# A change to a kernel

A Trainium2 kernel in raw Bass. Each change is traced through the code before it is run; then its result is given, and at the end why.

## The inputs

From the reference program:

~~~python
D_MODEL = 1024
BATCH = 1
SEQ = 256
DEPTH = 2
N_HEADS = 16
HEAD_DIM = D_MODEL // N_HEADS
MOBA_BLOCK = 256
MOBA_TOPK = 3
Q_CHUNK = 32
ROPE_THETA = 10000.0
RWKV_HEAD = 64
RWKV_HEADS = D_MODEL // RWKV_HEAD
DECAY_LORA = 64
AAA_LORA = 64
GATE_LORA = 128
LNX_EPS = 64e-5
D_FF = ((8 * D_MODEL // 3 + 127) // 128) * 128
CONV_WIDTH = 3
N_MIXERS = 2
N_ATTN_LAYERS = (DEPTH + N_MIXERS - 1) // N_MIXERS
N_RWKV_LAYERS = DEPTH // N_MIXERS
RMS_EPS = 1e-6
_first_inputs = first_inputs
_narrow_inputs = first_inputs
CHUNK = 64
Q_BLOCK = 128
D_MIX = D_MODEL
LRU_WIDTH = D_MIX // 2
LRU_BLOCKS = 8
LRU_BLOCK_W = LRU_WIDTH // LRU_BLOCKS
CONV_W = 4
RG_C = 8.0
ATTN_WIDTH = D_MIX - LRU_WIDTH
DIFF_HEADS = 4
DIFF_VDIM = ATTN_WIDTH // DIFF_HEADS
DIFF_DH = DIFF_VDIM // 2
D_IN = 2 * LRU_WIDTH + 3 * ATTN_WIDTH
D_FF_2 = 3 * D_MODEL
N_EXPERTS = 8
TOP_K = 2
N_DENSE = (DEPTH + 1) // 2
N_MOE = DEPTH // 2
EPS = 1e-6
MAX_OFFSET_CHUNKS = 64
_drawn_inputs = setup_inputs
def setup_inputs(seed=0):
    out = dict(first_inputs(seed))
    for name, value in second_inputs(seed + 1).items():
        if name != "x":
            out[name + "_2"] = value
    return out
def setup_inputs(seed=0):
    import zlib
    import numpy as np
    out = dict(_drawn_inputs(seed))
    spreads = {}
    factors = {'ada_b_2': 8.0,
     'ln1_g_2': 8.0,
     'ln2_g_2': 8.0,
     'conv_b_2': 64.0,
     'gate_a_w_2': 64.0,
     'gate_a_b_2': 64.0,
     'gate_x_w_2': 48.984,
     'gate_x_b_2': 64.0,
     'lru_lambda_2': 63.072,
     'lam_q1_2': 8.0,
     'lam_k1_2': 8.0,
     'lam_q2_2': 8.0,
     'lam_k2_2': 8.0,
     'subln_g_2': 8.0,
     'moe_router_2': 3.509,
     'moe_w_gate_2': 3.381,
     'moe_w_up_2': 3.159,
     'moe_w_down_2': 3.151,
     'final_g_2': 8.39,
     'conv_w_2': 8.0}
    for name, (base, spread) in spreads.items():
        noise = np.random.default_rng([zlib.crc32(name.encode()), seed]).standard_normal(out[name].shape)
        drawn = base * np.exp(spread * noise) if base else spread * noise
        out[name] = __import__('jax').numpy.asarray(drawn.astype(out[name].dtype))
    for name, factor in factors.items():
        out[name] = (out[name] * factor).astype(out[name].dtype)
    return out
~~~

## The kernel

This version passes the check below. Parts that the changes do not touch are left out, as marked.

~~~python
from contextlib import ExitStack
import math
import numpy as np
import concourse.bass as bass
from concourse import mybir
F32 = mybir.dt.float32
F32R = mybir.dt.float32r
I32 = mybir.dt.int32
ALU = mybir.AluOpType
ACT = mybir.ActivationFunctionType
AX = mybir.AxisListType.X
P = 128
T = 256
TT = T // P
D = 1024
KT = D // P
# ... lines 17 to 20 left out
SPLITS = 3
# ... lines 22 to 25 left out
HEADS = 16
DH = 64
# ... lines 28 to 30 left out
def const_table():
    cols, at = [], 0
# ... lines 33 to 44 left out
    rot = np.zeros((P, P))
# ... lines 46 to 60 left out
    for lv in range(7):
        half = 1 << lv
# ... lines 63 to 72 left out
VECTORS = [
# ... lines 74 to 79 left out
_at = 0
for _name, _n in VECTORS:
    VROW[_name] = _at
    _at += _n
# ... lines 84 to 90 stand in the diff
            if j < pairs:
                order.append((names[0], (l,), 0, j))
                order.append((names[1], (l,), 0, j))
            if j:
                order.append((names[2], (l,), 1, j - 1))
    first = ("ffn_w_gate", "ffn_w_up", "ffn_w_down")
# ... lines 97 to 107 left out
def expert_order():
    order = []
# ... lines 110 to 116 left out
def dense_layout(inputs):
    order = dense_order()
    out = np.empty((len(order), P, BLK), np.float32)
    for n, (name, at, rows, c) in enumerate(order):
# ... lines 121 to 124 left out
def expert_layout(inputs):
    order = expert_order()
    out = np.empty((EXPERTS, len(order), P, BLK), np.float32)
    for j, (kind, c, half) in enumerate(order):
# ... lines 129 to 140 left out
def vector_layout(inputs):
    rows = np.concatenate([np.asarray(inputs[name]).reshape(-1, P) for name, n in VECTORS])
    return np.ascontiguousarray(rows.T)
class Steps:
    def __init__(self, sem):
        self.sem, self.n = sem, 0
    def mark(self, ins):
        ins.then_inc(self.sem, 1)
        self.n += 1
    def link(self, eng, ins):
        self.mark(ins)
        eng.wait_ge(self.sem, self.n)
    def wait(self, eng):
        eng.wait_ge(self.sem, self.n)
def build(nc, a, out):
    with ExitStack() as ctx:
        names = {}
        def sb(name, shape, dt=F32, stage=ctx):
            names[name] = names.get(name, 0) + 1
            if names[name] > 1:
                name = f"{name}_{names[name]}"
            return stage.enter_context(nc.sbuf_tensor(name, shape, dt))
        def sem(name):
            return ctx.enter_context(nc.semaphore(name))
        pb = [ctx.enter_context(nc.psum_tensor(f"bank{i}", [P, 512], F32)) for i in range(8)]
# ... lines 166 to 172 left out
        xn = sb("xn", [P, TT, D])
        AT = sb("AT", [P, KT, T])
        stat = sb("stat", [P, 64])
        def const(name, lo=0, n=None):
            at, width = CONST[name]
            return cst[:, at + lo:at + lo + (width if n is None else n)]
        def v(name, i=0, n=1):
            return vec[:, VROW[name] + i:VROW[name] + i + n]
# ... lines 181 to 183 left out
        used = sem("used")
        at_ready = [sem(f"at_ready{i}") for i in range(4)]
        at_hi = sem("at_hi")
        at_lo = sem("at_lo")
        setup_in = sem("setup_in")
        cst_in = sem("cst_in")
        cst_rest = sem("cst_rest")
# ... lines 191 to 195 left out
        dve_step = Steps(sem("dve_step"))
        act_step = Steps(sem("act_step"))
        pool_step = Steps(sem("pool_step"))
        ident = const("ident")
        first, ffn_plan = {}, {}
        moe_first = 0
        for (name, at, rows, c) in dense_order():
            first.setdefault((name, at), moe_first)
            moe_first += 1
        first = {"qkv": first["attn_w_qkv", (0,)], "wo": first["attn_w_o", (0,)], "rwkv_wo": first["rwkv_w_o", (0,)],
                 **{f"rkv{m}": first["rwkv_w_rkv", (0, m)] for m in range(3)},
                 **{f"win{l}": first["w_in_2", (l,)] for l in range(2)}, **{f"wout{l}": first["w_out_2", (l,)] for l in range(2)},
                 **{l: first["ffn_w_gate", (l,)] for l in range(2)}, 2: first["ffn_w_gate_2", (0,)]}
# ... lines 209 to 225 left out
        order = expert_order()
# ... lines 227 to 240 left out
        def feed(sp, upto=None):
            while issued[0] < min(goal[0] + RING if upto is None else upto, moe_first + RING):
                issue(sp, issued[0])
                issued[0] += 1
        goal = [0]
        def ahead(m):
            goal[0] = m
            assert m <= moe_first
        def round_to(act, m):
            while rounded[0] < min(goal[0], m):
                n = rounded[0]
                rounded[0] += 1
                act.wait_ge(arrived[n % RING], 16 * (n // RING + 1))
                if n >= SPLITS:
                    act.wait_ge(used, n - SPLITS + 1)
                nc.scalar.copy(split[0][:, n % SPLITS, :], ring[:, n % RING, :]).then_inc(hi_ready, 1)
        def rest_to(dve, m):
            while rested[0] < min(goal[0], m):
                n = rested[0]
                rested[0] += 1
                dve.wait_ge(hi_ready, n + 1)
                nc.vector.tensor_tensor(split[1][:, n % SPLITS, :], ring[:, n % RING, :],
                                        split[0][:, n % SPLITS, :].bitcast(F32), ALU.subtract).then_inc(taken, 1)
        def landed(pe, m):
            pe.wait_ge(taken, m + 1)
        splitting, skipped = [0], [0]
        def new_split():
            splitting[0] += 1
            return splitting[0] - 1
# ... lines 270 to 273 left out
        def at_rest(dve, k, c, src=None):
            dve.wait_ge(at_hi, 4 * k + c + 1)
            src = AT if src is None else src
            w = slice(2 * c, 2 * c + 2)
            nc.vector.tensor_tensor(acts[1][:, w, :], src[:, w, :], acts[0][:, w, :].bitcast(F32), ALU.subtract).then_inc(at_lo, 1)
        acts = [None, None]
# ... lines 280 to 287 left out
                    def _(sp):
                        sp.dma_start(gain[:], row.broadcast_to([P, D])).then_inc(gain_in, 16)
# ... lines 290 to 299 left out
                    def _(dve):
                        dve.wait_ge(gain_in, 16 * (1 if k < 5 else 2))
                        for t in range(TT):
                            dve.wait_ge(rooted, TT * k + t + 1)
                            dve_step.link(dve, nc.vector.reciprocal(stat[:, t:t + 1], stat[:, t:t + 1]))
                            nc.vector.scalar_tensor_tensor(resid[:, t, :], resid[:, t, :], stat[:, t:t + 1], gain[:],
                                                           ALU.mult, ALU.mult).then_inc(normed, 1)
# ... lines 307 to 315 left out
            def act(self, act):
                self.act_rows(act)
                self.act_columns(act)
# ... lines 319 to 387 left out
                def _(sp):
                    feed(sp)
                @block.scalar
                def _(act):
                    norm.act(act)
                @block.vector
                def _(dve):
                    norm.dve(dve)
                @block.tensor
                def _(pe):
                    norm.pe(pe)
            return norm.no
        def to_features(pe, m, bank, no=None):
# ... lines 401 to 422 left out
        def project(pe, m, c, count, src, tile=None):
# ... lines 424 to 437 left out
        def add_projected(dve, end, scale=None, scratch=None, joined=False):
# ... lines 439 to 469 left out
                def _(sp):
                    sp.dma_start(out[0].rearrange("(t p) d -> p t d", p=P), resid[:]).then_inc(stored, 16)
                    sp.wait_ge(stored, 16)
        cos2, sin2 = const("cos"), const("sin")
# ... lines 474 to 477 left out
        lams_in = sem("lams_in")
        angles = sem("angles")
# ... lines 480 to 488 left out
        kh = sb("kh", [P, 16, P], stage=rwkv)
        V = sb("Vr", [P, TT, D], stage=rwkv)
# ... lines 491 to 499 left out
        fl = sb("fl", [P, 4, T], stage=heads_stage)
# ... lines 501 to 504 left out
        with ExitStack() as stage:
# ... lines 506 to 510 left out
            with nc.Block() as block:
                @block.sync
                def _(sp):
# ... lines 514 to 518 left out
                    sp.dma_start(cst[:, ROPE:], a["consts"][:, ROPE:]).then_inc(cst_rest, 16)
                    feed(sp)
                @block.gpsimd
                def _(pool):
                    pool.dma_start(posb[:], a["positions_2"][0:1, :].broadcast_to([P, T])).then_inc(pos_in, 16)
                    pool.dma_start(posq[:], a["positions_2"][0].rearrange("(t p) -> p t", p=P), allow_slow_non_contiguous=True).then_inc(lams_in, 16)
                    for i, n in enumerate(("lam_q1_2", "lam_k1_2", "lam_q2_2", "lam_k2_2")):
                        pool.dma_start(lams[:, i, :, :].rearrange("p l d -> p (l d)"),
                                       a[n].rearrange("(a l) d -> a (l d)", a=1).broadcast_to([P, 2 * DH])).then_inc(lams_in, 16)
# ... lines 528 to 537 left out
                def _(pe):
                    pe.wait_ge(early_in, 16)
                    norm.pe(pe)
                @block.vector
                def _(dve):
                    L = lambda ins: dve_step.link(dve, ins)
                    ts, tt = nc.vector.tensor_scalar, nc.vector.tensor_tensor
# ... lines 545 to 557 left out
                    ts(fl[:, 0, :], fl[:, 0, :], PI, -PI, ALU.min, ALU.max).then_inc(angles, 1)
# ... lines 559 to 561 left out
                    norm.dve_columns(dve)
        QK = sb("QK", [P, 16, T], stage=heads_stage)
        Va = sb("V", [P, TT, D], stage=heads_stage)
        raw_ready = sem("raw_ready")
# ... lines 566 to 626 stand in the diff
                    sin = const("sin").rearrange("p (a t) -> p a t", a=1).broadcast_to([P, 2, T])
# ... lines 628 to 635 stand in the diff
                        L(nc.vector.tensor_copy(fl[:, 3, :], posb[:]))
                        for t in range(TT):
                            dve_step.mark(ts(seen[:, t, :], fl[:, 3, :], cq[:, t:t + 1], 1.0, ALU.is_le, ALU.subtract))
# ... lines 639 to 645 stand in the diff
                        for i in range(2):
                            ins = nc.vector.reduce_sum(dots[:, i, :], lams[:, 2 * i, :, :], AX)
                        ins.then_inc(two_ready, 1)
                        lam = v("lru_lambda_2", 0, 8)
                        L(ts(sp8[:, 0, :], lam, -1.0, None, ALU.mult))
                        L(tt(sp8[:, 1, :], sp8[:, 0, :], lam, ALU.min))
                        ts(sp8[:, 0, :], sp8[:, 0, :], 0.0, None, ALU.max).then_inc(two_ready, 1)
                    def softplus():
                        dve.wait_ge(two_exp, 1)
                        ts(sp8[:, 2, :], sp8[:, 1, :], 1.0, None, ALU.add).then_inc(two_ready, 1)
# ... lines 656 to 661 left out
                        L(tt(sp8[:, 5, :], sp8[:, 5, :], sp8[:, 3, :], ALU.mult))
                        L(tt(sp8[:, 5, :], sp8[:, 5, :], sp8[:, 4, :], ALU.add))
                        L(tt(sp8[:, 5, :], sp8[:, 5, :], sp8[:, 1, :], ALU.mult))
                        L(tt(sp8[:, 5, :], sp8[:, 5, :], sp8[:, 0, :], ALU.add))
                        dve_step.mark(ts(decay8[:], sp8[:, 5, :], -8.0, None, ALU.mult))
# ... lines 667 to 822 stand in the diff
        gate_copied = sem("gate_copied")
        gate_pads = sem("gate_pads")
        convolved = sem("convolved")
        silued = sem("silued")
# ... lines 827 to 842 left out
        def load_lora(sp):
            for dst, name in ((w1, "rwkv_w1"), (a1, "rwkv_a1"), (g1, "rwkv_g1")):
                sp.dma_start(dst, a[name][0].rearrange("(k p) n -> p k n", p=P)).then_inc(lora_in, 16)
            sp.dma_start(V[0:64, 0, :], a["rwkv_w2"][0]).then_inc(lora_in, 16)
            sp.dma_start(V[64:P, 0, :], a["rwkv_a2"][0]).then_inc(lora_in, 16)
            sp.dma_start(V[:, 1, :], a["rwkv_g2"][0]).then_inc(lora_in, 16)
        def ffn(name, no, then, conv=None, scale=None, finished=None, norm=None):
# ... lines 850 to 873 left out
                    def _(sp):
                        sp.dma_start(silu_c[:], a["c_2"].broadcast_to([P, D])).then_inc(c_in, 16)
                        if name == 0:
                            feed(sp, at["gate", 6])
                            load_lora(sp)
                        feed(sp)
                    @block.gpsimd
                    def _(pool):
                        for n in range(ab, ab + len(places)):
                            l, i = places[slots[n - ab]]
                            if n >= 2:
                                pool.wait_ge(ada_summed, n - 1)
                            pool.dma_start(ada[:, n % 2, :], a["ada"][l, i]).then_inc(ada_in[n % 2], 16)
# ... lines 887 to 1044 left out
        norm = Norm(2, lambda f: v("norm_mix", KT + f), then=first["rkv1"], look=SPLITS, parts=False, joined=True)
# ... lines 1046 to 1048 left out
        C = P
        KR = sb("KR", [P, 16, 2, C], stage=rwkv)
# ... lines 1051 to 1064 left out
            mix = sb("mix", [P, 2, KT, T], stage=stage)
# ... lines 1066 to 1124 left out
        exps = sem("exps")
# ... lines 1126 to 1128 left out
        with ExitStack() as stage:
            mix = sb("mix", [P, 2, KT, T], stage=stage)
# ... lines 1131 to 1140 left out
            with nc.Block() as block:
                @block.sync
                def _(sp):
                    feed(sp)
# ... lines 1145 to 1257 left out
                def _(act):
                    for c in range(4):
                        at_round(act, numbers[0], c, mix[:, 0])
                    for q in range(12):
# ... lines 1262 to 1273 left out
                        if q == 4:
                            act.wait_ge(rkv_read, 4)
                            act.wait_ge(at_ready[3], numbers[2] + 1 - skipped[0])
                            for f in range(KT):
                                ins = nc.scalar.activation(rn[:, 2 * f:2 * f + 2, :], kh[:, 2 * f:2 * f + 2, :], ACT.Square,
                                                           scale=v("rwkv_k_k", f))
# ... lines 1280 to 1283 left out
                        if q == 7:
                            act.wait_ge(decays, 1)
                            act.wait_ge(at_lo, 4 * numbers[2] + 4)
                            nc.scalar.activation(E1, Ls, ACT.Exp, scale=CD).then_inc(exps, 1)
                            nc.scalar.activation(Lp, Lp, ACT.Exp, scale=CD).then_inc(exps, 1)
                            nc.scalar.activation(fac[:], fac[:], ACT.Exp, scale=CD).then_inc(exps, 1)
                            act.wait_ge(exps, 1)
                            nc.scalar.activation(Ls, Ls, ACT.Exp, scale=-CD).then_inc(exps, 1)
# ... lines 1292 to 1303 left out
        with ExitStack() as stage:
# ... lines 1305 to 1307 left out
            X, XT = (AT[:, 4 * i:4 * i + 4, :].rearrange("p k t -> p (k t)").rearrange("p (g h c) -> p g h c", g=2, h=4)
# ... lines 1309 to 1315 left out
            with nc.Block() as block:
                def heads(d, g):
                    return [(par, i, 4 * d + 2 * g + i) for par in range(2) for i in range(2)]
                @block.tensor
                def _(pe):
                    for r, (c, d) in enumerate(rounds):
                        for g in range(2):
                            if r:
# ... lines 1324 to 1334 stand in the diff
                        for lv in range(7):
                            at = 7 * r + lv
                            for g in range(2):
                                pe.wait_ge(level_in, 2 * at + g + 1)
# ... lines 1339 to 1356 left out
                        for g in range(2):
                            pe.wait_ge(x_new, 2 * (7 * r + 6) + g + 1)
                            for par, i, f in heads(d, g):
                                h = 2 * f + par
                                o = pb[2 * g + par][:, i * DH:(i + 1) * DH]
                                rows = slice(DH * par, DH * par + DH)
# ... lines 1363 to 1381 left out
                        for g in range(2):
                            pe.wait_ge(u_copied, 2 * r + g + 1)
                            for par, i, f in heads(d, g):
                                h, j = 2 * f + par, 2 * par + i
                                o = pb[2 * g + par][:, i * DH:(i + 1) * DH]
                                rows = slice(DH * par, DH * par + DH)
# ... lines 1388 to 1497 left out
                def _(sp):
                    sp.dma_start(lw[:], a["rwkv_lnx_w"][0:1, :].broadcast_to([P, D])).then_inc(lnx_in, 16)
                    sp.dma_start(lb[:], a["rwkv_lnx_b"][0:1, :].broadcast_to([P, D])).then_inc(lnx_in, 16)
                    feed(sp)
# ... lines 1502 to 1554 left out
        no = norm_turn(3, lambda f: v("norm_ffn", KT + f), then=ffn_plan[1]["gate", 0], look=2)
# ... lines 1556 to 1568 left out
        d_scored, d_masked, d_maxed, d_exped, d_mixed = (sem("d_" + n) for n in ("scored", "masked", "maxed", "exped", "mixed"))
        d_turned, d_copied, d_out, d_read = (sem("d_" + n) for n in ("turned", "copied", "out", "read"))
        o_sq, o_var, o_root, o_norm, o_turned = (sem("o_" + n) for n in ("sq", "var", "root", "norm", "turned"))
        def mixer(l, no, then, norm):
# ... lines 1573 to 1575 left out
            with ExitStack() as stage:
# ... lines 1577 to 1589 left out
                with nc.Block() as block:
                    @block.sync
                    def _(sp):
                        feed(sp)
# ... lines 1594 to 1618 left out
                                nc.tensor.matmul(pb[4 + b % 2][:], const("rot"), raw[:, b % 2, :], start=True,
                                                 stop=True).then_inc(rot2, 1)
# ... lines 1621 to 1673 left out
                    def _(dve):
# ... lines 1675 to 1727 left out
                        for c in range(2):
                            w = slice(2 * c, 2 * c + 2)
                            nc.vector.tensor_tensor(AT[:, w, :], xc[:, w, :], yr[:, w, :], ALU.mult).then_inc(at_ready[c], 1)
                        rest_to(dve, n1 + 3)
                lru.close()
                S = sb(f"S{l}", [P, 2, 2, 2 * T], stage=stage)
                st = sb(f"st{l}", [P, 4, 2, 3, TT], stage=stage)
                Pd = sb(f"Pd{l}", [P, 2, 2 * T], stage=stage)
                PT = sb(f"PT{l}", [P, 2, 2 * T], stage=stage)
# ... lines 1737 to 1740 left out
                sc = DH ** -0.5
                ahead(then + 2)
                norm = norm()
                with nc.Block() as block:
                    @block.tensor
                    def _(pe):
# ... lines 1747 to 1758 stand in the diff
                                pe.wait_ge(d_copied, 4 * l + h - 1)
                            for t in range(TT):
                                for kt in range(2):
                                    ins = nc.tensor.transpose(pb[4 + h % 2][:, kt * T + t * P:kt * T + (t + 1) * P],
                                                              Pd[:, h % 2, t * T + kt * P:t * T + (kt + 1) * P], ident)
# ... lines 1764 to 1787 left out
                        for c in range(4):
                            pe.wait_ge(at_lo, 4 * own + c + 1)
# ... lines 1790 to 1792 left out
                    def _(sp):
                        feed(sp)
                    @block.vector
                    def _(dve):
                        def first_half(h):
                            for c in range(2):
                                dve.wait_ge(d_scored, 8 * l + 2 * h + c + 1)
# ... lines 1800 to 1806 left out
                        def second_half(h):
# ... lines 1808 to 1882 left out
        no = norm_turn(5, gain_of(0, 0), shift(0, 0), turns=4, then=first["win0"])
        no = mixer(0, no, ffn_plan[2]["gate", 0], lambda: Norm(6, gain_of(0, 1), shift(0, 1), turns=5,
                                                               then=ffn_plan[2]["gate", 0], look=2, joined=True))
        make_gates(1)
        norm = Norm(7, gain_of(1, 0), shift(1, 0), turns=6, then=first["win1"], look=2, joined=True)
# ... lines 1888 to 1920 left out
                def _(sp):
                    sp.dma_start(router[:], a["moe_router_2"][0].rearrange("(k p) n -> p k n", p=P)).then_inc(router_in, 16)
                @block.gpsimd
                def _(pool):
                    pool.memset(yacc[:], 0.0).then_inc(m_y, 4)
# ... lines 1926 to 1935 left out
                    nc.tensor.matmul(pb[1][:, 0:E], const("before"), sel[:, 0, :], start=True, stop=True)
                    nc.tensor.matmul(pb[1][:, E:2 * E], const("before"), sel[:, 1, :], start=True, stop=False)
# ... lines 1938 to 1941 left out
                def _(act):
                    for j in range(SPLITS):
                        moe_hi(act, 0, j)
                    act.wait_ge(r_top, 1)
                    nc.scalar.activation(m[:, 4, :], m[:, 4, :], ACT.Exp).then_inc(r_exp, 1)
# ... lines 1947 to 2231 left out
                def _(pool):
                    for z in oe:
                        pool.memset(z[:].bitcast(F32), 0.0).then_inc(m_oe, 1)
                    pool.memset(ST[:].bitcast(F32), 0.0).then_inc(m_st, 1)
# ... lines 2236 to 2241 left out
                def _(pe):
                    gather(pe, 0)
                    pe.wait_ge(m_st, 1)
                    all_passes(pe, pe_pass)
                @block.scalar
                def _(act):
                    act_gathered(act, 0)
                    all_passes(act, act_pass)
                @block.vector
                def _(dve):
                    select(dve, 0, 0, False)
                    keep_gate(dve, 0, None)
                    dve_gathered(dve, 0)
                    all_passes(dve, dve_pass)
            with nc.Block() as block:
                @block.vector
                def _(dve):
                    for t in range(TT):
                        dve_step.mark(nc.vector.tensor_tensor(yacc[:, t, :], yacc[:, t, :], gates[1][:, 1, :], ALU.mult))
                    dve_step.wait(dve)
                    nc.vector.tensor_tensor(resid[:], resid[:], yacc[:], ALU.add)
# ... lines 2263 to 2267 left out
def kernel(**inputs):
# ... lines 2269 to 2274 left out
    for name, x in {**{name: inputs[name] for name in PLAIN}, **packed}.items():
        x = np.ascontiguousarray(x)
        arrays[f"in_{name}"] = x
        args[name] = nc.dram_tensor(f"in_{name}", x.shape, mybir.dt.from_np(x.dtype), kind="ExternalInput").ap()
# ... lines 2279 to 2281 left out
~~~

## The check

Each version is built for the chip and then run in the instruction-level simulator with its race detector on. The run must end, and the outputs must be finite and agree with the reference within bounds. A version can fail by a data race, a semaphore race, a deadlock, NaN or inf, wrong values, a read of memory that it has not written, or a refusal by the build. The simulator fills memory that was never written with NaN and refuses most reads of bytes that still belong to an earlier tile.

## Change 1, to the kernel above

~~~diff
--- before.py
+++ after.py
@@ -84,7 +84,7 @@
 VCOLS = _at
 GATE_PAIRS = (F1 // 256, F1 // 256, F2 // 256)
 def dense_order():
-    order = [("attn_w_qkv", (0,), 0, c) for c in range(12)]
+    order = [("attn_w_qkv", (0,), 0, c) for c in (0, 4, 1, 5, 2, 6, 3, 7, 8, 9, 10, 11)]
     order += [("attn_w_o", (0,), 1, c) for c in range(4)]
     def ffn(names, l, pairs):
         for j in range(pairs + 1):
@@ -566,61 +566,161 @@
         rot_done = sem("rot_done")
         qk_done = sem("qk_done")
         v_done = sem("v_done")
+        scored = sem("scored")
+        masked = sem("masked")
+        maxed = sem("maxed")
+        exped = sem("exped")
+        weighted = sem("weighted")
+        p_turned = sem("p_turned")
+        p_copied = sem("p_copied")
+        head_out = sem("head_out")
+        out_copied = sem("out_copied")
+        out_read = sem("out_read")
         with ExitStack() as stage:
-            raw = sb("raw", [P, 2, 2 * T], stage=stage)
-            rc = sb("rc", [P, 2, 2 * T], stage=stage)
-            rs = sb("rs", [P, 2, 2 * T], stage=stage)
+            PTS = 6
+            raw, rs = (AT[:, 4 * i:4 * i + 4, :].rearrange("p k t -> p (k t)").rearrange("p (b n) -> p b n", b=2) for i in range(2))
+            S = xn[:].rearrange("p a b -> p (a b)")[:, 0:1536].rearrange("p (b i n) -> p b i n", b=2, i=2)
+            own_PT = sb("PT", [P, 2, 2, 384], stage=stage)
+            kh_flat, V_flat = kh[:].rearrange("p a t -> p (a t)"), V[:].rearrange("p a t -> p (a t)")
+            PT = [z[:, 768 * i:768 * i + 768].rearrange("p (i n) -> p i n", i=2) for z in (kh_flat, V_flat) for i in range(2)]
+            PT += [own_PT[:, i] for i in range(2)]
+            st = sb("st", [P, 8, 2, 6], stage=stage)
+            heads = [sb(n, [P, KT, T], F32R, stage) for n in ("heads_hi", "heads_lo")]
+            sc = DH ** -0.5
+            spans = ((0, P), (P, 384))
             n0 = first["qkv"]
-            ahead(n0 + 12)
+            n1 = first["wo"]
+            after = ffn_plan[0]["gate", 0]
+            ahead(after + 2)
+            mine = new_split()
+            skipped[0] += 1
+            norm = Norm(1, lambda f: v("norm_ffn", f), then=after, look=2, joined=True)
+            pairs_at = {9: (0, 1), 10: (2, 3), 11: (4, 5)}
             with nc.Block() as block:
                 @block.sync
                 def _(sp):
                     feed(sp)
                 @block.tensor
                 def _(pe):
+                    def score(p):
+                        pe.wait_ge(qk_done, 2 * (p // 2) + 2)
+                        if p:
+                            pe.wait_ge(masked, p)
+                        for lo, hi, keys in ((0, P, P), (P, 384, T)):
+                            for i in range(2):
+                                rows = slice(DH * i, DH * i + DH)
+                                queries = slice(0, P) if lo == 0 else slice(P, T)
+                                ins = nc.tensor.matmul(pb[4 + i][:, lo:hi], QK[rows, p, queries], QK[rows, 8 + p, 0:keys],
+                                                       start=True, stop=True)
+                        ins.then_inc(scored, 1)
+                    def turn(p):
+                        pe.wait_ge(weighted, p + 1)
+                        for i in range(2):
+                            if p:
+                                pe.wait_ge(p_copied, 2 * (p - 1) + i + 1)
+                            for at in (0, P, 2 * P):
+                                ins = nc.tensor.transpose(pb[1 + i][:, at:at + P], S[:, p % 2, i, at:at + P], ident)
+                            ins.then_inc(p_turned, 1)
+                    def mix(p):
+                        pe.wait_ge(p_copied, 2 * p + 2)
+                        pe.wait_ge(v_done, p // 2 + 1)
+                        if p >= 2 and p % 2 == 0:
+                            pe.wait_ge(out_read, p // 2)
+                        elif p >= 2:
+                            pe.wait_ge(at_lo, 4 * mine + p // 2)
+                        at = p % 2 * T
+                        for half, (cols, probs) in enumerate(((slice(at, at + T), slice(0, T)), (slice(at + P, at + T), slice(T, T + P)))):
+                            for i in range(2):
+                                h = 2 * p + i
+                                ins = nc.tensor.matmul(pb[3][DH * i:DH * i + DH, cols], Va[:, half, h * DH:(h + 1) * DH],
+                                                       PT[p % PTS][:, i, probs], start=(half == 0), stop=(half == 1))
+                        ins.then_inc(head_out, 1)
                     pe.wait_ge(cst_in, 16)
                     for i in range(12):
-                        bank = pb[i % 3]
-                        if i >= 3:
-                            if i - 3 < 8:
-                                pe.wait_ge(raw_ready, i - 2)
-                            else:
-                                pe.wait_ge(v_done, i - 3 - 8 + 1)
+                        bank = pb[0 if i % 2 else 7]
+                        if 2 <= i < 10:
+                            pe.wait_ge(raw_ready, i - 1)
+                        elif i >= 10:
+                            pe.wait_ge(v_done, i - 9)
                         if i < 8:
                             to_features(pe, n0 + i, bank, None if i else no)
                         else:
                             to_tokens(pe, n0 + i, bank)
                         if 1 <= i <= 8:
-                            b = i - 1
-                            pe.wait_ge(raw_ready, b + 1)
-                            if b >= 2:
-                                pe.wait_ge(qk_done, b - 1)
-                            nc.tensor.matmul(pb[4 + b % 2][:], const("rot"), raw[:, b % 2, :], start=True,
+                            pe.wait_ge(raw_ready, i)
+                            if i >= 2:
+                                pe.wait_ge(qk_done, i - 1)
+                            nc.tensor.matmul(pb[6][:], const("rot"), raw[:, (i - 1) % 2, :], start=True,
                                              stop=True).then_inc(rot_done, 1)
+                        if 3 <= i <= 10:
+                            score(i - 3)
+                        if i >= 4:
+                            turn(i - 4)
+                        for p in pairs_at.get(i, ()):
+                            mix(p)
+                    for c in range(4):
+                        pe.wait_ge(at_lo, 4 * mine + c + 1)
+                        project(pe, n1 + c, c, 4, heads)
+                        if c == 0:
+                            mix(6)
+                            mix(7)
+                    norm.pe(pe)
                 @block.scalar
                 def _(act):
-                    for b in range(8):
-                        round_to(act, n0 + b + 3)
-                        act.wait_ge(used, n0 + b + 1)
-                        if b >= 2:
-                            act.wait_ge(qk_done, b - 1)
-                        nc.scalar.copy(raw[:, b % 2, :], pb[b % 3][:]).then_inc(raw_ready, 1)
-                    for b in range(4):
-                        round_to(act, n0 + 8 + b + 3)
-                        act.wait_ge(used, n0 + 8 + b + 1)
-                        nc.scalar.copy(Va[:, :, b * 256:(b + 1) * 256],
-                                       pb[(8 + b) % 3][:].rearrange("p (t n) -> p t n", t=2)).then_inc(v_done, 1)
-                        if b == 1:
-                            act.wait_ge(angles, 1)
-                            act.wait_ge(qk_done, 8)
-                            nc.scalar.activation(sin2, fl[:, 0, :], ACT.Sin)
-                            nc.scalar.activation(cos2, fl[:, 2, :], ACT.Sin).then_inc(angles, 1)
-                        if b == 2:
+                    def exps(p):
+                        act.wait_ge(maxed, p + 1)
+                        for i in range(2):
+                            for t, (lo, hi) in enumerate(spans):
+                                nc.scalar.activation(S[:, p % 2, i, lo:hi], S[:, p % 2, i, lo:hi], ACT.Exp, scale=sc,
+                                                     bias=st[:, p, i, t:t + 1], accum_out=st[:, p, i, 2 + t:3 + t]).then_inc(exped, 1)
+                    def copies(p):
+                        if p >= PTS:
+                            act.wait_ge(head_out, p - PTS + 1)
+                        for i in range(2):
+                            act.wait_ge(p_turned, 2 * p + i + 1)
+                            nc.scalar.copy(PT[p % PTS][:, i, :], pb[1 + i][:, 0:384]).then_inc(p_copied, 1)
+                    def outs(p):
+                        act.wait_ge(head_out, p + 1)
+                        ins = nc.scalar.copy(heads[0][:, p, :], pb[3][:, p % 2 * T:p % 2 * T + T])
+                        if p % 2:
+                            ins.then_inc(at_hi, 1)
+                        else:
+                            ins.then_inc(out_copied, 1)
+                    for i in range(12):
+                        round_to(act, n0 + i + 3)
+                        if 0 <= i - 4 <= 7:
+                            exps(i - 4)
+                        if i >= 5:
+                            copies(i - 5)
+                        for p in pairs_at.get(i - 1, ()):
+                            outs(p)
+                        if i == 1:
                             act.wait_ge(two_ready, 2)
                             nc.scalar.activation(sp8[:, 1, :], sp8[:, 1, :], ACT.Exp).then_inc(two_exp, 1)
                             nc.scalar.activation(dots[:], dots[:], ACT.Exp).then_inc(two_exp, 1)
+                        if i == 2:
                             act.wait_ge(two_ready, 3)
                             nc.scalar.activation(sp8[:, 5, :], sp8[:, 2, :], ACT.Ln).then_inc(two_exp, 1)
+                        act.wait_ge(used, n0 + i + 1)
+                        bank = pb[0 if i % 2 else 7]
+                        if i < 8:
+                            if i >= 2:
+                                act.wait_ge(qk_done, i - 1)
+                            nc.scalar.copy(raw[:, i % 2, :], bank[:]).then_inc(raw_ready, 1)
+                        else:
+                            b = i - 8
+                            nc.scalar.copy(Va[:, :, b * 256:(b + 1) * 256],
+                                           bank[:].rearrange("p (t n) -> p t n", t=2)).then_inc(v_done, 1)
+                    copies(7)
+                    for p in (4, 5, 6, 7):
+                        outs(p)
+                    round_to(act, n1 + 4)
+                    act.wait_ge(angles, 1)
+                    act.wait_ge(qk_done, 8)
+                    nc.scalar.activation(sin2, fl[:, 0, :], ACT.Sin)
+                    nc.scalar.activation(cos2, fl[:, 2, :], ACT.Sin)
+                    round_to(act, after + 2)
+                    norm.act(act)
                 @block.vector
                 def _(dve):
                     cos = const("cos").rearrange("p (a t) -> p a t", a=1).broadcast_to([P, 2, T])
@@ -628,8 +728,6 @@
                     L = lambda ins: dve_step.link(dve, ins)
                     ts, tt = nc.vector.tensor_scalar, nc.vector.tensor_tensor
                     def visible():
-                        dve.wait_ge(lams_in, 80)
-                        dve.wait_ge(angles, 2)
                         dve_step.mark(ts(posq[:], posq[:], 6, None, ALU.arith_shift_right))
                         L(ts(posb[:], posb[:], 6, None, ALU.arith_shift_right))
                         dve_step.mark(nc.vector.tensor_copy(cq[:], posq[:]))
@@ -639,7 +737,6 @@
                         dve_step.wait(dve)
                         dve_step.mark(ts(seen[:], seen[:], BIG, None, ALU.mult))
                     def products():
-                        dve.wait_ge(lams_in, 80)
                         for i in range(2):
                             dve_step.mark(tt(lams[:, 2 * i, :, :], lams[:, 2 * i, :, :], lams[:, 2 * i + 1, :, :], ALU.mult))
                         dve_step.wait(dve)
@@ -667,156 +764,74 @@
                         for l in range(2):
                             L(tt(nlam[:, l:l + 1], dots[:, 1, l:l + 1], dots[:, 0, l:l + 1], ALU.subtract))
                             L(ts(nlam[:, l:l + 1], nlam[:, l:l + 1], -lam0[l], None, ALU.add))
+                    def rope(b):
+                        three = lambda z: z.rearrange("p (f t) -> p f t", f=2)
+                        c = b // 2 + 4 * (b % 2)
+                        qk = QK[:, 2 * c:2 * c + 2, :]
+                        dve.wait_ge(raw_ready, b + 1)
+                        dve_step.mark(tt(qk, three(raw[:, b % 2, :]), cos, ALU.mult))
+                        dve.wait_ge(rot_done, b + 1)
+                        L(tt(three(rs[:, b % 2, :]), three(pb[6][:]), sin, ALU.mult))
+                        tt(qk, qk, three(rs[:, b % 2, :]), ALU.add).then_inc(qk_done, 1)
+                    def first_half(p):
+                        dve.wait_ge(scored, p + 1)
+                        if p >= 2:
+                            dve.wait_ge(p_turned, 2 * (p - 1))
+                        for t, (lo, hi) in enumerate(spans):
+                            for i in range(2):
+                                ins = nc.vector.tensor_tensor_reduce(out=S[:, p % 2, i, lo:hi], in0=pb[4 + i][:, lo:hi],
+                                                                     in1=const("causal", lo, hi - lo), scale=1.0, scalar=-3.0e38,
+                                                                     op0=ALU.add, op1=ALU.max, accum_out=st[:, p, i, t:t + 1])
+                                if t == 1 and i == 1:
+                                    ins.then_inc(masked, 1)
+                                else:
+                                    dve_step.mark(ins)
+                        dve.wait_ge(masked, p + 1)
+                        ts(st[:, p, :, 0:2], st[:, p, :, 0:2], -sc, None, ALU.mult).then_inc(maxed, 1)
+                    def second_half(p):
+                        dve.wait_ge(exped, 4 * (p + 1))
+                        L(nc.vector.reciprocal(st[:, p, :, 4:6], st[:, p, :, 2:4]))
+                        for i in range(2):
+                            for t, (lo, hi) in enumerate(spans):
+                                ins = ts(S[:, p % 2, i, lo:hi], S[:, p % 2, i, lo:hi], st[:, p, i, 4 + t:5 + t], None, ALU.mult)
+                                if i == 1 and t == 1:
+                                    ins.then_inc(weighted, 1)
+                                else:
+                                    dve_step.mark(ins)
+                    def low_part(p):
+                        if p % 2:
+                            dve.wait_ge(at_hi, 4 * mine + p // 2 + 1)
+                        else:
+                            dve.wait_ge(out_copied, p // 2 + 1)
+                        ins = tt(heads[1][:, p, :], pb[3][:, p % 2 * T:p % 2 * T + T], heads[0][:, p, :].bitcast(F32), ALU.subtract)
+                        if p % 2:
+                            ins.then_inc(at_lo, 1)
+                        else:
+                            ins.then_inc(out_read, 1)
                     dve.wait_ge(cst_in, 16)
-                    for b in range(8):
-                        three = lambda z: z.rearrange("p (f t) -> p f t", f=2)
-                        rest_to(dve, n0 + b + 3)
-                        dve.wait_ge(raw_ready, b + 1)
-                        dve_step.mark(nc.vector.tensor_tensor(three(rc[:, b % 2, :]), three(raw[:, b % 2, :]), cos, ALU.mult))
-                        dve.wait_ge(rot_done, b + 1)
-                        dve_step.link(dve, nc.vector.tensor_tensor(three(rs[:, b % 2, :]), three(pb[4 + b % 2][:]), sin, ALU.mult))
-                        nc.vector.tensor_tensor(QK[:, 2 * b:2 * b + 2, :].rearrange("p f t -> p (f t)"), rc[:, b % 2, :],
-                                                rs[:, b % 2, :], ALU.add).then_inc(qk_done, 1)
-                    rest_to(dve, n0 + 11)
-                    products()
-                    rest_to(dve, n0 + 12)
-                    visible()
-                    softplus()
-                    dve.wait_ge(cst_rest, 16)
-        scored = sem("scored")
-        masked = sem("masked")
-        maxed = sem("maxed")
-        exped = sem("exped")
-        weighted = sem("weighted")
-        p_turned = sem("p_turned")
-        p_copied = sem("p_copied")
-        head_out = sem("head_out")
-        out_copied = sem("out_copied")
-        with ExitStack() as stage:
-            S = sb("S", [P, 2, 384], stage=stage)
-            Pr = sb("Pr", [P, 2, 384], stage=stage)
-            PT = sb("PT", [P, 2, 384], stage=stage)
-            st = sb("st", [P, HEADS, 6], stage=stage)
-            sc = DH ** -0.5
-            n0 = first["wo"]
-            ahead(n0 + 3)
-            no = new_split()
-            skipped[0] += 1
-            with nc.Block() as block:
-                @block.sync
-                def _(sp):
-                    feed(sp)
-                @block.tensor
-                def _(pe):
-                    def score(h):
-                        if h >= 2:
-                            pe.wait_ge(masked, h - 1)
-                        lo, f = DH * (h % 2), h // 2
-                        q, kk = QK[lo:lo + DH, f, :], QK[lo:lo + DH, 8 + f, :]
-                        bank = pb[h % 2]
-                        nc.tensor.matmul(bank[:, 0:P], q[:, 0:P], kk[:, 0:P], start=True, stop=True)
-                        nc.tensor.matmul(bank[:, P:384], q[:, P:T], kk[:, :], start=True, stop=True).then_inc(scored, 1)
-                    def turn(h):
-                        pe.wait_ge(weighted, h + 1)
-                        if h >= 2:
-                            pe.wait_ge(p_copied, h - 1)
-                        bank = pb[2 + h % 2]
-                        for i in range(3):
-                            at = [0, P, 2 * P][i]
-                            ins = nc.tensor.transpose(bank[:, at:at + P], Pr[:, h % 2, [0, P, 2 * P][i]:[0, P, 2 * P][i] + P], ident)
-                        ins.then_inc(p_turned, 1)
-                    def mix(h):
-                        pe.wait_ge(p_copied, h + 1)
-                        if h >= 4 and h % 2 == 0:
-                            pe.wait_ge(out_copied, h // 2 - 1)
-                        lo, pt = DH * (h % 2), PT[:, h % 2, :]
-                        o = pb[4 + h // 2 % 2][lo:lo + DH, 0:T]
-                        nc.tensor.matmul(o, Va[:, 0, h * DH:(h + 1) * DH], pt[:, 0:T], start=True, stop=False)
-                        nc.tensor.matmul(o[:, P:T], Va[:, 1, h * DH:(h + 1) * DH], pt[:, T:T + P], start=False,
-                                         stop=True).then_inc(head_out, 1)
-                    for i in range(HEADS + 2):
-                        if i < HEADS:
-                            score(i)
-                        if 1 <= i <= HEADS:
-                            turn(i - 1)
-                        if i >= 2:
-                            mix(i - 2)
-                @block.vector
-                def _(dve):
-                    def first_half(h):
-                        dve.wait_ge(scored, h + 1)
-                        if h >= 2:
-                            dve.wait_ge(exped, 2 * (h - 1))
-                        nc.vector.tensor_tensor(S[:, h % 2, :], pb[h % 2][:, 0:384], const("causal"), ALU.add).then_inc(masked, 1)
-                        dve.wait_ge(masked, h + 1)
-                        dve_step.mark(nc.vector.reduce_max(st[:, h, 0:1], S[:, h % 2, 0:P], AX))
-                        dve_step.link(dve, nc.vector.reduce_max(st[:, h, 1:2], S[:, h % 2, P:384], AX))
-                        nc.vector.tensor_scalar(st[:, h, 0:2], st[:, h, 0:2], -sc, None, ALU.mult).then_inc(maxed, 1)
-                    def second_half(h):
-                        dve.wait_ge(exped, 2 * (h + 1))
-                        dve_step.link(dve, nc.vector.reciprocal(st[:, h, 4:6], st[:, h, 2:4]))
-                        if h >= 2:
-                            dve.wait_ge(p_turned, h - 1)
-                        dve_step.mark(nc.vector.tensor_scalar(Pr[:, h % 2, 0:P], S[:, h % 2, 0:P], st[:, h, 4:5], None, ALU.mult))
-                        nc.vector.tensor_scalar(Pr[:, h % 2, P:384], S[:, h % 2, P:384], st[:, h, 5:6], None,
-                                                ALU.mult).then_inc(weighted, 1)
-                    for h in range(HEADS + 1):
-                        if h in (2, 4, 6):
-                            rest_to(dve, n0 + h // 2)
-                        if h >= 1:
-                            second_half(h - 1)
-                        if h < HEADS:
-                            if h >= 2:
-                                dve.wait_ge(weighted, h - 1)
-                            first_half(h)
-                @block.scalar
-                def _(act):
-                    def copies(h):
-                        act.wait_ge(p_turned, h + 1)
-                        if h >= 2:
-                            act.wait_ge(head_out, h - 1)
-                        nc.scalar.copy(PT[:, h % 2, :], pb[2 + h % 2][:, 0:384]).then_inc(p_copied, 1)
-                    def outs(f):
-                        act.wait_ge(head_out, 2 * f + 2)
-                        nc.scalar.copy(AT[:, f, :], pb[4 + f % 2][:, 0:T]).then_inc(out_copied, 1)
-                        if f % 2:
-                            act.wait_ge(out_copied, f + 1)
-                            nc.scalar.copy(acts[0][:, f - 1:f + 1, :], AT[:, f - 1:f + 1, :]).then_inc(at_hi, 1)
-                    for i in range(HEADS + 3):
-                        if i in (0, 2, 4):
-                            round_to(act, n0 + i // 2 + 1)
-                        if i < HEADS:
-                            act.wait_ge(maxed, i + 1)
-                            for t, (lo, hi) in enumerate(((0, P), (P, 384))):
-                                nc.scalar.activation(S[:, i % 2, lo:hi], S[:, i % 2, lo:hi], ACT.Exp, scale=sc,
-                                                     bias=st[:, i, t:t + 1], accum_out=st[:, i, 2 + t:3 + t]).then_inc(exped, 1)
-                        if 1 <= i <= HEADS:
-                            copies(i - 1)
-                        if i >= 3 and i % 2 == 1:
-                            outs((i - 3) // 2)
-            after = ffn_plan[0]["gate", 0]
-            ahead(after + 2)
-            norm = Norm(1, lambda f: v("norm_ffn", f), then=after, look=2, joined=True)
-            with nc.Block() as block:
-                @block.sync
-                def _(sp):
-                    feed(sp)
-                @block.scalar
-                def _(act):
-                    round_to(act, after + 2)
-                    norm.act(act)
-                @block.tensor
-                def _(pe):
-                    for c in range(4):
-                        pe.wait_ge(at_lo, 4 * no + c + 1)
-                        project(pe, n0 + c, c, 4, acts)
-                    norm.pe(pe)
-                @block.vector
-                def _(dve):
-                    for c in range(4):
-                        at_rest(dve, no, c)
+                    for i in range(12):
+                        if i == 4:
+                            dve.wait_ge(cst_rest, 16)
+                        if 0 <= i - 4 <= 7:
+                            first_half(i - 4)
+                        rest_to(dve, n0 + i + 3)
+                        if i == 0:
+                            dve.wait_ge(lams_in, 80)
+                            products()
+                        if 0 <= i - 2 <= 7:
+                            rope(i - 2)
+                        if i == 1:
+                            visible()
+                        if i == 2:
+                            softplus()
+                        if 0 <= i - 4 <= 7:
+                            second_half(i - 4)
+                        for p in pairs_at.get(i - 1, ()):
+                            low_part(p)
+                    for p in (4, 5, 6, 7):
+                        low_part(p)
                     rest_to(dve, after + 2)
-                    add_projected(dve, n0 + 4, joined=True)
+                    add_projected(dve, n1 + 4, joined=True)
                     norm.dve(dve)
         heads_stage.close()
         ffn_no = norm.no
@@ -1324,11 +1339,14 @@
                                 pe.wait_ge(o_copied, 2 * (r - 1) + 2)
                                 if c == 0 or r == 2:
                                     pe.wait_ge(s_copied, 2 * min(r, 2))
-                            for j, (par, i, f) in enumerate(heads(d, g)):
+                            for par, i, f in [(par, i, 4 * d + 2 * g + i) for i in range(2) for par in range(2)]:
                                 rows = slice(DH * par, DH * par + DH)
                                 both = KR[rows, 2 * f + c, :, :].rearrange("p a t -> p (a t)")
                                 nc.tensor.matmul(pb[4 * g + par][:, i * 256:(i + 1) * 256], bet[rows, 2 * f + c, :], both,
                                                  start=True, stop=True)
+                            for par, i, f in [(par, i, 4 * d + 2 * g + i) for i in range(2) for par in range(2)]:
+                                rows = slice(DH * par, DH * par + DH)
+                                both = KR[rows, 2 * f + c, :, :].rearrange("p a t -> p (a t)")
                                 ins = nc.tensor.matmul(pb[4 * g + 2 + par][:, i * 256:(i + 1) * 256], kh[rows, 2 * f + c, :],
                                                        both, start=True, stop=True)
                             ins.then_inc(pairs_done, 1)
@@ -1747,12 +1765,13 @@
                         def score(h):
                             if h >= 2:
                                 pe.wait_ge(d_masked, 8 * l + 2 * (h - 1))
-                            for c in range(2):
-                                rows = slice(DH * c, DH * c + DH)
-                                for t in range(TT):
+                            for t in range(TT):
+                                for c in range(2):
+                                    rows = slice(DH * c, DH * c + DH)
                                     ins = nc.tensor.matmul(pb[2 * (h % 2) + c][:, t * T:(t + 1) * T],
                                                            QK[rows, h, t * P:(t + 1) * P], QK[rows, 4 + h, :], start=True, stop=True)
-                                ins.then_inc(d_scored, 1)
+                                    if t == TT - 1:
+                                        ins.then_inc(d_scored, 1)
                         def turn(h):
                             pe.wait_ge(d_mixed, 4 * l + h + 1)
                             if h >= 2:
~~~

### Trace

1. Hunks in order.
- `dense_order`: the qkv blocks are stored as 0,4,1,5,2,6,3,7,8..11.
- Attention: two stages become one block. `raw`/`rs` alias `AT`, `S` aliases `xn`, and four `PT` slots alias `kh` and `V`. `own_PT` and `heads` are new, and `st` is reshaped. Banks: 0/7 projection, 1/2 transposes, 3 head output, 4/5 scores, 6 rotation. Semaphores `scored` through `out_read`, `at_hi`, `at_lo`.
- `visible`/`products`: waits on `lams_in` and `angles` are removed or moved.
- New DVE helpers `rope`, `low_part`; `first_half`, `second_half` are rewritten per pair.
- RWKV pair matmuls and mixer `score`: loop order only.

2. Does the permuted order reach the right features? `c = b // 2 + 4 * (b % 2)` gives 0,4,1,5,2,6,3,7 for b=0..7, equal to the stored order. Pair p needs q block p//2 and k block 4+p//2, which are b=2(p//2) and the next. `qk_done, 2 * (p // 2) + 2` is 2 for p=0,1 and 8 for p=6,7. The indices agree.

3. Projection banks. i=2 rewrites bank 7 after `raw_ready` 1 (copy of i=0). i=9 rewrites bank 0 after `raw_ready` 8 (copy of i=7). i=10 rewrites bank 7 after `v_done` 1 (copy of i=8), and i=11 waits for 2. Bank 6: the rotation at i=2 waits for `qk_done` 1, so rope(0) has read it. `raw` slot 0 is rewritten at ACT i=2 after `qk_done` 1. These are closed.

4. Could the joined loops deadlock?
- Trip 4: PE at i=3 gives scored 1; DVE first_half(0) gives maxed 1; ACT exps(0) gives exped 4; DVE second_half(0) gives weighted 1; PE turn(0) at i=4 proceeds. ACT's earlier `round_to(n0+7)` needs used n0+4, met by the projection of PE trip 3.
- Trip 5: PE score(2) needs qk_done 4 from rope(3) at DVE trip 5, whose rot_done 4 comes from PE trip 4.
- Trip 9: score(6) needs qk_done 8 from rope(7), DVE trip 9.
- Tail: the loops split chunks through n0+13, so n1 and n1+1 are ready. Project c=0 needs one `at_lo`. mix(6) needs out_read 3 from low_part(4), and mix(7) needs low_part(5). outs(6) then follows.

No cycle is visible.

5. Softmax data. `S[p%2]` is rewritten after `p_turned` 2(p-1): for p=2 that is 2, both transposes of pair 0. Scores are rewritten after `masked` p. The scale step waits for the last of four reductions. DVE is strict FIFO, and `masked, p+1` names the final one, so the earlier three have passed before it. `exped` 4(p+1) counts all four exps. Copies(6) reuses PT slot 0 after head_out 1. This part holds.

6. Is `tensor_tensor_reduce` legal here? It takes one PSUM input (bank 4+i) and one SBUF input (`causal`), and writes fp32 to SBUF. The limit of one PSUM tensor input is kept. DVE waits for `cst_rest` 16 at i=4, before first_half(0), so the mask is loaded.

7. Removed waits. `visible` lost `lams_in` 80, but `products()` runs at i=0 behind `dve.wait_ge(lams_in, 80)`, and 16 + 4·16 = 80 includes `posq`. The dropped `angles` 2 guarded nothing printed: `visible` writes `fl[:, 3, :]`, while ACT reads planes 0 and 2. ACT's table overwrite still waits for `qk_done` 8. Softplus: two_ready 2 at DVE i=0, two_exp 2 at ACT i=1, two_ready 3 at DVE i=2, then Ln. No circle.

8. Aliases. The `AT` and `xn` readers of the preceding norm sit in the previous block. `kh` and `V` hold 2048 words per partition, and 1536 are used. Their other users in this interval are not printed. The space total cannot be formed.

9. Accumulation in bank 3. mix(p) writes `pb[3][DH*i:DH*i+DH, cols]` with cols at 0 for even p and 256 for odd. Half 0 sets start and half 1 accumulates. i=0 and i=1 are in different quadrants. mix(1)'s start clears bits over the bank, but mix(0) has finished accumulating, and bits are not data. Values survive.

10. Are the accesses of bank 3 by different engines separated? The columns are disjoint, yet all lie in one 2 KiB bank, and both parities use all four quadrants.
- PE trip 9 issues mix(0), then mix(1). For p=1 neither `p >= 2` branch applies, so only `p_copied` 4 and `v_done` 1 are awaited.
- ACT trip 10 runs outs(0) after `act.wait_ge(head_out, 1)`, met by mix(0) alone. exps(6) and copies(5) before it need score(6) and turn(5), both issued ahead of mix(0). Nothing puts outs(0) after mix(1).

11. Does a later pair have the missing order? mix(2) waits for `out_read` 1, the end of low_part(0). low_part(1) comes next on DVE and reads `pb[3][:, 256:512]`, waiting only for at_hi 4*mine+1. mix(2) writes `pb[3][:, 0:256]` without waiting for low_part(1); only mix(3) waits for `at_lo` 4*mine+1. So the PE write and the DVE read are released at about the same moment, in the same bank and quadrants. The pattern returns for mix(4) against low_part(3). mix(6) is likewise released by low_part(4), just before low_part(5).

12. A second pairing: ACT runs outs(0) then outs(1). The first raises out_copied 1 and releases low_part(0), which reads bank 3 while ACT reads bank 3 for outs(1). The Trainium skill's PSUM page says two engines on one bank × quadrant collide whatever the columns, reads against reads included, and that guarding must be by bank, not address. The old code alternated banks 4 and 5 and held the next write to a bank behind `out_copied`.

13. Remaining places. The RWKV reorder gives each matmul its own operands and a later `pairs_done`. In mixer `score`, c=0 signals at t=1, after both writes to its bank. The banks used by `project` are left out, so its overlap with bank 3 is open.

14. Weighing. Indices, handshakes and deadlock order hold on the printed lines. The fault found is bank 3 being shared by halves: mix(1) against outs(0) is possible, and mix(2) against low_part(1) and outs(1) against low_part(0) are likely on almost any schedule. The forecast is a PSUM bank conflict, reported as a data race. The doubt is whether the detector looks at whole banks or only at bytes, since by bytes every access is ordered.

Verdict before the run: it fails with a data race (chance of passing: 40 in 100).

### Result

The version failed with a data race.

~~~text
PsumBankConflict: PSUM bank conflict (core 0): Activation READ(bank3) and the earlier PE WRITE(bank3) both use PSUM bank 3, partitions 0-31, and nothing orders them: the earlier instruction is PE instruction #575 and engine Activation is only synchronized with PE instructions through #572.
Prior Instruction I-864 :  PE Matmult out=[dt.float32@bank3_set+384:[[512, 64], [1, 128]]] in=[dt.float32@kh_set+1024:[[2048, 128], [1, 128]], dt.float32@V_set+1152:[[2048, 128], [1, 64]]] start_tensor_calc=False stop_tensor_calc=True tile_size=(128, 64) tile_position=(0, 0) 
Current Instruction I-1277 : ACT TensorCopy wait:S[head_out]>=1 out=[dt.float32r@heads_hi_set:[[2048, 128], [1, 256]]] in=[dt.float32@bank3_set:[[512, 128], [1, 256]]]  update:S[out_copied]++1
~~~

## Trying a fix

Step 10 found this: PE instruction #575, columns 384 on, is mix(1), while Activation's outs(0), released by `head_out` 1, is synchronized only through #572. Steps 11 and 12 name the sibling pairs. Making every `mix(p)` await `low_part(p - 1)` orders all three engines on bank 3.

~~~diff
--- before.py
+++ after.py
@@ -625,7 +625,7 @@
                         pe.wait_ge(p_copied, 2 * p + 2)
                         pe.wait_ge(v_done, p // 2 + 1)
-                        if p >= 2 and p % 2 == 0:
-                            pe.wait_ge(out_read, p // 2)
-                        elif p >= 2:
+                        if p % 2:
+                            pe.wait_ge(out_read, p // 2 + 1)
+                        elif p:
                             pe.wait_ge(at_lo, 4 * mine + p // 2)
                         at = p % 2 * T
~~~

Bank 3 now passes mix(p), outs(p), low_part(p), mix(p+1) in turn, so no two engines meet there. The risk is a deadlock: mix(1) waits in PE trip 9 for low_part(0) in DVE trip 10, whose scores, transposes and projection PE issued earlier; mix(3), mix(5) and mix(7) close alike. The larger doubt is the left-out banks of `project`, which may include bank 3, and the aliases of `kh`, `V` and `xn`. On balance a pass is likelier. Chance of passing: 69 in 100.

The patched version passed the check.

The pass confirms that the new waits end the bank 3 conflict, that no deadlock follows and that the outputs agree; the patched version was not run on a chip. The patch cures the fault. It gives up running `mix(p + 1)` while the other half of bank 3 is read, also inside a pair of mixes. The aliases of `kh`, `V` and `xn`, and the banks of `project`, raised nothing in this run but rest on left-out lines.

## Why change 1 failed

The deciding rule is that two engines are kept apart by bank × 32-partition quadrant, whatever the columns. The check applies it, and the Trainium skill's PSUM page states it. Before the change, pairs alternated between banks 4 and 5, and `out_copied` held back the next write to a bank. A chip would be harmed where the accesses overlap in time: that page reports error 1004 and mostly wrong data for a colliding reader.

The trace in hindsight. The forecast was right. Step 10 decided it by naming `outs(0)` and `mix(1)`, the pair in the message.

The doubt in step 14, whether the detector looks at whole banks, is settled: it does. Step 14 called this pair only "possible" and the others "likely", yet the message named this one. The others, `mix(2)` with `low_part(1)` and `outs(1)` with `low_part(0)`, were not run to a message. The patched version orders both.

Steps 8 and 13 rest partly on left-out users of `kh` and `V` and on the left-out banks of `project`. The passing simulator run raised nothing there but settles nothing for the chip.

To carry over. When a change packs two results into halves of one PSUM bank, check that each engine's read waits for every write already issued to that bank × quadrant, and that any later access to it by another engine waits for that read. Disjoint columns do not separate them.
